# A change to a kernel

A Trainium2 kernel in Tile. Each change is traced through the code before it is run; then its result is given, and at the end why.

## The inputs

From the reference program:

~~~python
D_MODEL = 1024
BATCH = 1
SEQ = 256
DEPTH = 2
HEAD_DIM = 64
MIX_WIDTH = D_MODEL
DIFF_WIDTH = MIX_WIDTH // 2
DIFF_HEADS = DIFF_WIDTH // (2 * HEAD_DIM)
SWA_WIDTH = MIX_WIDTH - DIFF_WIDTH
SWA_Q_HEADS = SWA_WIDTH // HEAD_DIM
SWA_KV_HEADS = 2
SWA_GROUP = SWA_Q_HEADS // SWA_KV_HEADS
WINDOW = 128
BLOCK = 128
D_FF = ((8 * D_MODEL // 3 + 127) // 128) * 128
ROPE_THETA = 10000.0
ALPHA = (2.0 * DEPTH) ** 0.25
BETA = (8.0 * DEPTH) ** -0.25
LN_EPS = 1e-5
RMS_EPS = 1e-5
DQ = DIFF_HEADS * 2 * HEAD_DIM
DK = DIFF_HEADS * 2 * HEAD_DIM
DV = DIFF_HEADS * 2 * HEAD_DIM
SQ = SWA_Q_HEADS * HEAD_DIM
SK = SWA_KV_HEADS * HEAD_DIM
SV = SWA_KV_HEADS * HEAD_DIM
IN_COLS = DQ + DK + DV + SQ + SK + SV
CHUNK = 64
D_A = D_MODEL // 2
S5_H = 16
S5_G = D_A // S5_H
S5_P = 64
DT_MIN = 1e-3
DT_MAX = 1e-1
D_B = D_MODEL - D_A
POOL_WINDOWS = (2, 4, 8, 16)
POOL_GROUPS = len(POOL_WINDOWS)
POOL_C = D_B // POOL_GROUPS
SB_HEADS = 16
SB_HEAD_DIM = D_MODEL // SB_HEADS
TOP_K = 2
def setup_inputs(seed=0):
    out = dict(first_inputs(seed))
    for name, value in second_inputs(seed + 1).items():
        if name != "x":
            out[name + "_2"] = value
    return out
def setup_inputs(seed=0):
    import zlib
    import numpy as np
    out = dict(_drawn_inputs(seed))
    spreads = {}
    factors = {'swa_sink': 8.0,
     's5_lambda_re_2': 8.0,
     's5_b_im_2': 2.894,
     's5_c_re_2': 2.69,
     's5_c_im_2': 3.368,
     'ln_ffn_g_2': 3.963}
    for name, (base, spread) in spreads.items():
        noise = np.random.default_rng([zlib.crc32(name.encode()), seed]).standard_normal(out[name].shape)
        drawn = base * np.exp(spread * noise) if base else spread * noise
        out[name] = jnp.asarray(drawn.astype(out[name].dtype))
    for name, factor in factors.items():
        out[name] = (out[name] * factor).astype(out[name].dtype)
    return out
~~~

## The kernel

This version passes the check below. Parts that the changes do not touch are left out, as marked.

~~~python
import math
from contextlib import ExitStack
import concourse.bass as bass
import concourse.tile as tile
from concourse import mybir
from concourse._compat import with_exitstack
F32 = mybir.dt.float32
F32R = mybir.dt.float32r
BF16 = mybir.dt.bfloat16
I32 = mybir.dt.int32
AF = mybir.ActivationFunctionType
ALU = mybir.AluOpType
AX = mybir.AxisListType
PSUM = bass.MemoryType.PSUM
P = 128
# ... lines 16 to 27 left out
class Ring:
# ... lines 29 to 31 left out
        self.tiles = []
# ... lines 33 to 39 left out
    def pump(self):
        while len(self.tiles) < len(self.loads):
            i = len(self.tiles)
            for q in self.pools:
                while q[2] and q[2][0] in self.done:
                    q[2].pop(0)
# ... lines 46 to 63 left out
class K:
    def __init__(self, ctx, tc, I, consts, out):
        self.tc, self.nc, self.I, self.out = tc, tc.nc, I, out
# ... lines 67 to 70 left out
        self.ua = self.pool(ctx, "ua")
        self.rp = self.pool(ctx, "rp", side="right")
        self.ps = self.pool(ctx, "ps", space=PSUM)
# ... lines 74 to 77 left out
        self.pre = []
# ... lines 79 to 83 left out
    def bank(self, tag="w"):
        return self.ps.tile([P, 512], F32, tag=tag, name="bank_" + tag, bufs=4)
# ... lines 86 to 97 left out
        nc, I, cp = self.nc, self.I, self.cp
# ... lines 99 to 123 left out
    def warm_up(self, n):
        if n == 2:
            self.zeros = self.sp.tile([P, 512], F32, tag="qs", name="zeros", bufs=3)
# ... lines 127 to 130 left out
    def half_consts(self):
        t = self.cp.tile([P, 6, P], BF16, name="hconsts")
        m = self.sp.tile([P, 4, P], F32, tag="qs", name="masks", bufs=3)
# ... lines 134 to 137 left out
    def transposes_in(self, x, tt, between=None):
        nc = self.nc
        for b in range(2):
# ... lines 141 to 149 left out
            if between is not None:
                between = between()
    def plain_transposes_in(self, x, tt, between=None, act=False):
        for b in range(2):
# ... lines 154 to 162 left out
            if between is not None:
                between = between()
# ... lines 165 to 174 left out
    def layer_norm(self, acc, half, row, transposed=True, src=None, done=None, mid=None, xT=None,
                   store=None, over=None):
        nc, x = self.nc, self.x
        V, G = nc.vector, nc.gpsimd
# ... lines 179 to 183 left out
        turn = self.plain_transposes_in if transposed == "plain" else self.transposes_in
# ... lines 185 to 192 left out
        hc = [slice(0, 512), slice(512, 1024)]
        def resid(tt, hs=(0, 1)):
# ... lines 195 to 218 left out
        def scale(tt, between=None):
            for h in range(2):
                if h == 1 and between is not None:
                    between()
# ... lines 223 to 226 left out
        if over is not None:
# ... lines 228 to 236 left out
            if over[4] is not None:
                def between():
# ... lines 239 to 241 left out
                turn(x, 0, between)
                resid(1, (1,))
                stats(1)
            else:
# ... lines 246 to 248 left out
                turn(x, 0, rest, act=True)
                done(0)
                scale(1)
                turn(x, 1)
# ... lines 253 to 257 left out
            done(1, lambda: turn(x, 1))
# ... lines 259 to 268 left out
        if transposed:
            turn(x, 0)
# ... lines 271 to 273 left out
        if transposed:
            turn(x, 1)
        if done is not None:
            done(1)
    def colunit(self, parts, lo_engs=None):
# ... lines 279 to 281 left out
        for i, (sel, src) in enumerate(parts):
# ... lines 283 to 308 left out
    def rowunit(self, src, lo_eng=None, tiles=None, copy=None):
        hi, lo = tiles or [self.sp.tile([P, D], F32R, tag=t, name=t, bufs=2) for t in ("rh", "rl")]
        (copy or self.nc.scalar.copy)(hi, src)
        if isinstance(lo_eng, tuple):
            for e, c in zip(lo_eng, (slice(0, 512), slice(512, 1024))):
# ... lines 314 to 324 left out
    def T(self, acc, st, unit, first, last, tts=(0, 1), hs=(0, 1)):
        sh, sl = st
        hi, lo = unit
        mm = self.nc.tensor.matmul
        for tt in tts:
            a, b = sh[:, tt * P:(tt + 1) * P], sl[:, tt * P:(tt + 1) * P]
            for h in hs:
                cols = slice(512 * h, 512 * h + 512)
                mm(acc[tt][h], a, hi[:, cols], start=first, stop=False)
                mm(acc[tt][h], a, lo[:, cols], start=False, stop=False)
                mm(acc[tt][h], b, hi[:, cols], start=False, stop=last)
# ... lines 336 to 339 left out
        src = lambda c0, n: w_in[:, c0:c0 + n].rearrange("(k p) c -> p k c", p=P)
# ... lines 341 to 361 left out
    def proj_T(self, out, unit, tt, between=None):
        hi, lo = unit
        mm = self.nc.tensor.matmul
        sl = slice(tt * P, tt * P + P)
        for b in range(2):
            for i, x in enumerate((self.xh, self.xl)):
                for k in range(4 * b, 4 * b + 4):
                    mm(out, x[:, k, sl], hi[:, :, k, :], start=(i == k == 0), stop=False)
        if between is not None:
            between()
        for k in range(8):
            mm(out, self.xh[:, k, sl], lo[:, :, k, :], start=False, stop=(k == 7))
    def T_skew(self, acc, sts, units, first, last):
        n = len(units)
        for tt in range(2):
# ... lines 377 to 379 left out
    def ffn_cols(self, i, lo_engs=None, fine=False):
# ... lines 381 to 383 left out
        (ig, G), (iu, U) = self.fch
        cs = slice(hf * P, hf * P + P)
        ks = (slice(0, 4), slice(4, 8)) if fine else (slice(0, 8),)
# ... lines 387 to 402 left out
    def ffn_pre(self):
        def first():
            self.pre = [self.ffn_cols(0, (self.nc.vector, self.nc.gpsimd), True)]
        def second():
            self.pre.append(self.ffn_cols(1, (self.nc.vector, self.nc.gpsimd), True))
        return first, second
    def plain_pre(self):
        def first():
            self.pre = [self.plain_unit((self.nc.vector, self.nc.gpsimd))]
        def second():
            self.pre.append(self.plain_unit((self.nc.vector, self.nc.gpsimd)))
        return first, second
    def head(self, j, between=None):
# ... lines 416 to 418 left out
        self.proj_T(b, self.pre[j], 0, between)
        self.hb.append(b)
    def ffn(self, row, next_pre, hooks={}):
        nc = self.nc
        sp = self.sp
        acc = None
        rows = {}
        queue = []
        new_g = lambda: sp.tile([P, 2, 256], F32R, tag="rt", name="gg", bufs=3)
        new_s = lambda: sp.tile([P, 2, 256], F32, tag="qs", name="sg", bufs=3)
# ... lines 429 to 431 left out
        def down(last=False):
            nonlocal acc
            i, gg = queue.pop(0)
            if acc is None:
                acc = self.new_acc()
            self.T(acc, (gg[:, 0], gg[:, 1]), rows.pop(i), i == 0, last)
            if i + 2 < NF:
                rows[i + 2] = self.ffn_rows(i + 2)
        u = list(self.pre)
        g2 = [new_g() for _ in range(2)]
        tok = {}
        def proj(j, tt):
            b = self.bank()[:, :256]
            self.proj_T(b, u[j], tt)
            return b
        def head(j, tt, b=None):
# ... lines 448 to 454 left out
        def head_tr(j, tt):
            b = self.bank()[:, :P]
            nc.tensor.transpose(b, tok.pop((j, tt)), self.ident)
            split_g(g2[j], slice(tt * P, tt * P + P), b)
# ... lines 459 to 470 left out
        for i in range(2, NF - 1):
# ... lines 472 to 483 left out
            split_g(gg, slice(0, 256), g)
# ... lines 485 to 491 left out
        _, gg = queue.pop()
        before, last = rows.pop(NF - 2), rows.pop(NF - 1)
# ... lines 494 to 529 left out
        self.layer_norm(acc, True, row() if callable(row) else row, done=self.head,
                        over=(no, over1, over2, over3, over4, over5))
# ... lines 532 to 574 left out
        nc, I, cp = self.nc, self.I, self.cp
# ... lines 576 to 588 left out
        nc, G, cp = self.nc, self.nc.gpsimd, self.cp
# ... lines 590 to 630 left out
    def plain_unit(self, lo_engs=None):
# ... lines 632 to 635 left out
        else:
            u = self.colunit([(lambda t, m=m, k=k: t[:, m, k], W[:, m, k])
                              for k in (slice(0, 4), slice(4, 8)) for m in range(2)], lo_engs)
# ... lines 639 to 643 left out
        V, G = self.nc.vector, self.nc.gpsimd
# ... lines 645 to 652 left out
    def mixer_pre(self):
        def first():
            self.pre = [self.plain_unit((self.nc.vector, self.nc.gpsimd))]
        def second():
            self.pre.append(self.sq_unit(0))
# ... lines 658 to 669 left out
    def proj_out(self, b):
        qs = self.sp.tile([P, 2, 256], F32, tag="qs", name="qs", bufs=3)
        self.nc.scalar.copy(qs.rearrange("p m t -> p (m t)"), b)
        return qs
    def rope(self, qs, dst, cos, sin):
# ... lines 675 to 677 left out
        nc.tensor.matmul(rb, self.rotT, qs[:, :m].rearrange("p m t -> p (m t)"), start=True, stop=True)
        t = self.sp.tile([P, 2, 256], F32, tag="rt", name="rt", bufs=3)
        bc = lambda a: a[:, None, :].to_broadcast([P, m, 256])
        nc.gpsimd.tensor_mul(dst, qs[:, :m], bc(cos))
        nc.vector.tensor_mul(t[:, :m], rb.rearrange("p (m t) -> p m t", m=m), bc(sin))
# ... lines 683 to 693 left out
    def swa_scores(self, b):
        nc = self.nc
        outs = [self.bank("acc").rearrange("p (q k) -> p q k", q=2) for _ in range(2)]
        for qt in range(2):
            for kv, sv in enumerate(outs):
                rows = slice(64 * kv, 64 * kv + 64)
# ... lines 700 to 707 left out
        V = nc.vector
# ... lines 709 to 722 left out
    def swa_av(self, b, pts):
        nc = self.nc
        o = self.bank()[:, :256]
        for kb in range(2):
            for kv in range(2):
                cols = slice(64 * kv, 64 * kv + 64)
# ... lines 729 to 732 left out
    def diff_scores(self, h):
        nc = self.nc
        outs = [self.bank("acc").rearrange("p (q k) -> p q k", q=2) for _ in range(2)]
        for qt in range(2):
            for c, sv in enumerate(outs):
                rows = slice(64 * c, 64 * c + 64)
# ... lines 739 to 743 left out
        V = nc.vector
        ps = []
# ... lines 746 to 755 left out
        V.scalar_tensor_tensor(s1, s1, self.neglam[l], s0, op0=ALU.mult, op1=ALU.mult)
# ... lines 757 to 760 left out
    def mixer(self, l, row, next_pre):
# ... lines 762 to 769 left out
        ukv, u0 = self.pre
        GV = (nc.gpsimd, nc.vector)
        qs = lambda: self.sp.tile([P, 2, 256], F32, tag="qs", name="qs", bufs=3)
        tok = {}
        def by_token(j, tt):
            if tt == 0:
                b = self.hb[j]
            else:
                b = self.bank()[:, :256]
                self.proj_T(b, self.pre[j], tt)
# ... lines 780 to 787 left out
        def tr(j, tt, bank):
            t = tok.pop((j, tt))
            for m in range(2 if j else 1):
                nc.tensor.transpose(bank[:, m * 256 + tt * P:m * 256 + tt * P + P], t[:, m * P:m * P + P], self.ident)
        def dvproj(c, unit):
            b = self.bank()
            for tt in range(2):
                self.proj_T(b[:, 256 * tt:256 * tt + 256], unit, tt)
# ... lines 796 to 808 left out
        qkv = qs()
# ... lines 810 to 812 left out
        q0 = qs()
# ... lines 814 to 827 left out
        T_[0] = trs(A_.pop(0))
# ... lines 829 to 832 left out
        self.swa_av(0, T_.pop(0))
        T_[1] = trs(A_.pop(1))
# ... lines 835 to 839 left out
        self.swa_av(1, T_.pop(1))
        T_[2] = trs(A_.pop(2))
# ... lines 842 to 844 left out
        r0 = next(g1)
        dvproj(1, v1)
        self.swa_av(2, T_.pop(2))
        T_[3] = trs(A_.pop(3))
        DA[2] = self.diff_soft(l, 2, self.diff_scores(2))
        DT[0] = self.at_T(DA.pop(0), "pT")
        self.swa_av(3, T_.pop(3))
        DS[3] = self.diff_scores(3)
        r1 = next(g1)
        o = [self.bank() for _ in range(2)]
        def av(h):
            aT = DT.pop(h)
# ... lines 857 to 863 left out
        DT[1] = self.at_T(DA.pop(1), "pT")
        av(0)
        DA[3] = self.diff_soft(l, 3, DS.pop(3))
        self.yl = self.wk.tile([P, 4, 256], F32R, tag="dq", name="yl2")
        av(1)
        DT[2] = self.at_T(DA.pop(2), "pT")
        acc = self.new_acc()
        first(0, r0)
        g2 = self.rows_units()
        r2 = next(g2)
        nc.scalar.preload_act_table_set("silu_and_others")
        av(2)
        DT[3] = self.at_T(DA.pop(3), "pT")
        first(1, r1)
        d01 = self.ring.take()
        pre = [self.in_steps(next_pre[0])]
        pre[0]("copy")
        pre[0]("sub", 0.75, nc.gpsimd)
        r3 = next(g2)
# ... lines 883 to 885 left out
        for qt in range(2):
            ms = self.sm(4, "ms")
            jk = self.wk.tile([P, 512], F32, tag="on", name="on", bufs=2)
# ... lines 889 to 894 left out
            else:
                junk = self.wk.tile([P, P], BF16, tag="onj", name="onj")
                nc.vector.tensor_mul(j4, o4, dsc[:, :, None].to_broadcast([P, 4, P]))
# ... lines 898 to 908 left out
        pre[0]("sub", 1, nc.gpsimd)
        pre[0]("free")
        norm = lambda qt: nc.vector.tensor_mul(*jks[qt], rss[qt][:, :, None].to_broadcast([P, 4, P]))
# ... lines 912 to 915 left out
        def third(tt, hs=(0, 1)):
# ... lines 917 to 933 left out
        pre.append(self.in_steps(next_pre[1]))
# ... lines 935 to 947 left out
        pre[1]("copy")
        pre[1]("sub", 0.5, nc.gpsimd)
# ... lines 950 to 958 left out
        def over3():
            pre[1]("sub", 1, nc.gpsimd)
            pre[1]("free")
        no = lambda: None
        self.layer_norm(acc, False, row, done=self.head, over=(no, over1, over2, over3, over4, no))
# ... lines 964 to 984 left out
    def s5_alloc(self, pool, bp):
        t = lambda shape, name: pool.tile(shape, F32, name=name)
        self.tc_, self.ts_ = (t([P, 16, 64], n) for n in ("s5c", "s5s"))
        self.mt_ = t([P, 4, 4, 64], "s5m")
        self.bp = bp
        bt = [self.s5_b(b, [P, 2, 4, P], f"BT{b}") for b in range(4)]
        self.BT = [[bt[b][:, c] for b in range(4)] for c in range(2)]
# ... lines 992 to 998 left out
        nc, I = self.nc, self.I
# ... lines 1000 to 1013 left out
    def s5_params(self, tp):
        nc = self.nc
        R0, Q0, L, b_re, b_im, c_re, c_im = self.s5raw
        V, G = nc.vector, nc.gpsimd
# ... lines 1018 to 1020 left out
        for t in BD + self.KT + [self.mt_[:, :, :, 0:1]]:
            G.memset(t, 0.0)
        V.tensor_copy(L2.rearrange("n (g s) -> n g s", g=2), L[:, :, None].to_broadcast([16, 2, 64]))
# ... lines 1024 to 1048 left out
        for r in range(4):
            V.tensor_copy(self.mt_[:, r, :, 1:], t1[:, r::4, None].to_broadcast([P, 4, 63]))
        V.tensor_mul(t1, sn, sn)
        V.tensor_scalar(t2, t1, -2.0, 1.0, op0=ALU.mult, op1=ALU.add)
        V.scalar_tensor_tensor(w2, sn, 2.0, cs, op0=ALU.mult, op1=ALU.mult)
        V.tensor_mul(t1, w2, w2)
        V.tensor_scalar(wc, t1, -2.0, 1.0, op0=ALU.mult, op1=ALU.add)
        V.scalar_tensor_tensor(ws, w2, 2.0, t2, op0=ALU.mult, op1=ALU.mult)
# ... lines 1057 to 1076 left out
        while k < 64:
            for j in range(0, k, 32):
# ... lines 1079 to 1081 left out
                W = lambda w: w[:, :, None].to_broadcast([P, 16, n])
# ... lines 1083 to 1097 left out
        def cmul(dr, di, ar, ai, br, bi, u, v, halves=None):
            V.tensor_mul(u, ar, br)
            V.tensor_mul(v, ai, bi)
            for rows, o in (halves or [(slice(0, P), lambda t: t)]):
# ... lines 1102 to 1104 left out
            for rows, o in (halves or [(slice(0, P), lambda t: t)]):
                V.tensor_add(o(di)[rows], u[rows], v[rows])
        def transposed(dst, src, scale=None):
# ... lines 1108 to 1113 left out
                nc.scalar.mul(dst, pt, scale)
        bc16 = lambda a: a[:, :, None].to_broadcast([P, 16, 16])
        u, v = sm("u", [P, 16, 16]), sm("v", [P, 16, 16])
        bb = [[sm(f"bb{i}{c}", [P, 16, 16]) for c in range(2)] for i in range(2)]
        halves = [(slice(0, 64), lambda t: t[:, :, 0:16]), (slice(64, P), lambda t: t[:, :, 16:32])]
        cmul(*bb[0], bc16(fr), bc16(fi), b_re, b_im, u, v)
        yield
        flat = lambda t: t.rearrange("p n h -> p (n h)")
        cds = [tp.tile([P, 4, 2, 64], F32, tag="cd", name=f"cd{c}", bufs=2) for c in range(2)]
        for cd, src in zip(cds, (c_re, c_im)):
            for g in range(2):
                V.tensor_scalar(cd[:, :, g], src, self.gmask[:, g:g + 1], None, op0=ALU.mult)
        yield
        for c, cd in enumerate(cds):
            transposed(flat(self.CT[0][c]), cd.rearrange("p q g s -> p (q g s)"), -1.0 if c else None)
        yield
        def spread(k):
            b, nb = bb[k % 2], bb[(k + 1) % 2]
            for c in range(2):
                for rows, o in halves:
                    V.tensor_copy(o(BD[c])[rows], b[c][rows])
            if k < 3:
                cmul(*nb, bc16(lbr), bc16(lbi), *b, u, v)
        spread(0)
        yield
        for k in range(4):
            for c in range(2):
                transposed(self.BT[c][3 - k].rearrange("p q s -> p (q s)"), flat(BD[c]))
            if k < 3:
                pt = self.bank()[:, :P].rearrange("p (q o) -> p q o", q=4)
                for n in range(16):
                    q, r = divmod(n, 4)
                    for c in range(2):
                        nc.tensor.matmul(pt[32 * r:32 * r + 32, q, :], BD[c][:, n], self.CT[0][c][:, n],
                                         start=(c == 0), stop=(c == 1))
                spread(k + 1)
                for r in range(4):
                    rows = slice(32 * r, 32 * r + 32)
                    V.tensor_copy(self.KT[k][rows, :, rows], pt[rows])
            yield
        bc32 = lambda a: a[:, :, None].to_broadcast([P, 16, 32])
        u, v = (tp.tile([P, 16, 32], F32, tag="cd", name=n_, bufs=2) for n_ in ("u2", "v2"))
        for k in range(3):
            (cr, nci), (c1r, nc1i) = self.CT[k], self.CT[k + 1]
            V.tensor_mul(u, cr, bc32(lbr))
            V.tensor_mul(v, nci, bc32(lbi))
            V.tensor_add(c1r, u, v)
            V.tensor_mul(u, nci, bc32(lbr))
            V.tensor_mul(v, cr, bc32(lbi))
            V.tensor_sub(nc1i, u, v)
            yield
        while True:
            yield
    def ab_loads(self):
        nc, I = self.nc, self.I
        wi, wo = I["ab_w_in_2"][0], I["ab_w_out_2"][0]
        L = []
        for c in range(4):
            L.append(lambda t, c=c: nc.sync.dma_start(
                t.rearrange("p (k c) -> p k c", k=8),
                wi[:, 256 * c:256 * c + 256].rearrange("(k p) c -> p k c", p=P)))
        rows = lambda u: (lambda t: nc.sync.dma_start(
            t.rearrange("p (r c) -> p r c", r=2), wo[256 * u:256 * u + 256, :].rearrange("(r p) c -> p r c", p=P)))
        L.append(rows(2))
        L.append(lambda t: nc.sync.dma_start(
            t.rearrange("p (k c) -> p k c", k=4), I["s5_w_glu_2"][0].rearrange("(k p) c -> p k c", p=P)))
        L += [rows(3), rows(0), rows(1)]
        return L
    def s5_layer(self, wk, sc, projected, row, head, scanned):
        nc = self.nc
        V, G = nc.vector, nc.gpsimd
        mm = nc.tensor.matmul
        uT = wk.tile([P, 4, 4, 64], F32, tag="uT", name="uT")
        vtok = self.sp.tile([P, 2, 512], F32, tag="rl", name="vtok", bufs=2)
        poolw = self.sp.tile([P, 4, P], F32, tag="rl", name="poolw", bufs=2)
        G.dma_start(poolw, self.I["pool_w_2"][0].rearrange("g c d -> c g d"))
        poolm = [self.sp.tile([P, 2, 384], F32, tag="rh", name="poolm", bufs=2) for _ in range(2)]
        for i, t in enumerate(poolm):
            G.dma_start(t.rearrange("p g c -> p (g c)"), self.consts[:, NC0 + 512 + 768 * i:NC0 + 1280 + 768 * i])
        S = [sc.tile([P, 2, 4, 65], F32, name=f"S{i}") for i in range(4)]
# ... lines 1194 to 1211 stand in the diff
                V.tensor_copy(uT[:, 2 * c + m, :, 32 * tt:32 * tt + 32],
                              b[:, m * P:m * P + P].rearrange("p (j b) -> p b j", b=4))
        u_tok(0, 0)
        u_tok(1, 0)
        u_tr(0, 0)
# ... lines 1217 to 1259 stand in the diff
                y = bank[:, q % 2]
                for k in range(3):
                    mm(y[:, k:3], self.KT[k][:, q], uT[:, q, 0:3 - k], start=(k == 0), stop=False)
                for b in range(4):
                    for c in range(2):
                        for r in range(4):
                            n = 4 * q + r
                            s = S[r][:, c, q, b // 3:b // 3 + 64]
                            mm(y[rows_of(r), b], self.CT[(b + 1) % 4][c][:, n], s,
                               start=(b == 3 and c == 0), stop=(b >= 2 and c == 1))
            ybank[h] = bank
        def out_gelu(h):
            qs = (2 * h, 2 * h + 1)
            bank = ybank.pop(h)
            C = math.sqrt(2.0 / math.pi)
            tq = self.sp.tile([P, 2, 256], F32, tag="qs", name="gt", bufs=3)
            ts = [tq[:, i] for i in range(2)]
            for q, t in zip(qs, ts):
                V.scalar_tensor_tensor(yT[:, q], uT[:, q].rearrange("p b j -> p (b j)"), self.dcol[:, q:q + 1],
                                       bank[:, q % 2].rearrange("p b j -> p (b j)"), op0=ALU.mult, op1=ALU.add)
                nc.scalar.activation(t, yT[:, q], AF.Square)
                nc.scalar.activation(t, t, AF.Copy, scale=0.044715 * C, bias=C)
            yield
            for q, t in zip(qs, ts):
                V.tensor_mul(t, t, yT[:, q])
                nc.scalar.activation(t, t, AF.Tanh)
            yield
            for q, t in zip(qs, ts):
                V.scalar_tensor_tensor(yT[:, q], t, 1.0, yT[:, q], op0=ALU.add, op1=ALU.mult)
                nc.scalar.copy(yh[:, q], yT[:, q])
            yield
            for q in qs:
                V.tensor_sub(yl[:, q], yT[:, q], f(yh[:, q]))
            for q in qs:
                G.tensor_scalar(yT[:, q], yT[:, q], 0.25, None, op0=ALU.mult)
            yield
        yT, pT = (self.s5_b(i, [P, 4, 256], n) for i, n in ((0, "yT"), (3, "pT")))
        ph, pl = (self.s5_b(i, [P, 4, 256], n, F32R) for i, n in ((1, "ph"), (2, "pl")))
        def vproj(c, tt):
            b = self.bank("acc")[:, :256]
            self.proj_T(b, vu[c], tt)
            nc.scalar.copy(vtok[:, tt, 256 * c:256 * c + 256], b)
        def pooled(g):
            b = self.bank("acc")[:, :256]
            M = poolm[g // 2][:, g % 2]
            cs = slice(P * g, P * g + P)
            mm(b, vtok[:, 0, cs], M[:, 0:256], start=True, stop=False)
            mm(b[:, P:256], vtok[:, 1, cs], M[:, 256:384], start=False, stop=True)
            nc.scalar.copy(pT[:, g], b)
        def poolproj(g):
            b = self.bank("acc")[:, :256]
            mm(b, poolw[:, g], pT[:, g], start=True, stop=True)
            nc.scalar.activation(ph[:, g], b, AF.Copy, scale=self.pscale[:, g:g + 1])
            pbank[g] = b
        def poolrest(g):
            V.scalar_tensor_tensor(pl[:, g], pbank.pop(g), self.pscale[:, g:g + 1], f(ph[:, g]),
                                   op0=ALU.mult, op1=ALU.subtract)
        acc = None
        def trow(r):
            nonlocal acc
            acc = acc or self.new_acc()
            self.T(acc, (ph[:, r], pl[:, r]), rows.pop(r), r == 0, False)
        rows = {}
        def rowsplit(r, eng):
            if r % 2 == 0:
                rows["W"] = self.ring.take()
            i, W = rows["W"]
# ... lines 1327 to 1359 stand in the diff
        self.ucount = 1
# ... lines 1361 to 1380 stand in the diff
        oh = wk.tile([P, 4, 256], F32R, tag="uT", name="goh")
        ol = self.s5_b(3, [P, 4, 256], "gol", F32R)
        for mp in range(2):
            b = self.bank()
            for m in range(2):
                o = b[:, m * 256:m * 256 + 256]
                for k in range(4):
                    cs = slice((2 * mp + m) * P, (2 * mp + m) * P + P)
                    mm(o, gu[0][:, k, cs], yh[:, k], start=(k == 0), stop=False)
                    mm(o, gu[0][:, k, cs], yl[:, k], start=False, stop=False)
                    mm(o, gu[1][:, k, cs], yh[:, k], start=False, stop=(k == 3))
            th = self.sp.tile([P, 512], F32, tag="qs", name="th", bufs=3)
            nc.scalar.activation(th, b, AF.Tanh, scale=0.25)
            yv = yT[:, 2 * mp:2 * mp + 2]
            V.scalar_tensor_tensor(yv.rearrange("p m t -> p (m t)"), th, 1.0, yv.rearrange("p m t -> p (m t)"),
                                   op0=ALU.add, op1=ALU.mult)
            for m in range(2):
                il = lambda t: t[:, 2 * mp + m].rearrange("p (j b) -> p b j", b=4)
                src = yT[:, 2 * mp + m].rearrange("p (b j) -> p b j", b=4)
                nc.scalar.copy(il(oh), src)
                V.tensor_sub(il(ol), src, f(il(oh)))
            if mp == 0:
                i23, W = self.ring.take()
                units.append(self.rowunit(W[:, 0:D], (V, G), [self.s5_b(t, [P, D], n, F32R)
                                                              for t, n in ((1, "phr"), (2, "plr"))]))
            else:
                un = [t.rearrange("p m k c -> p (m k c)")[:, :D] for t in self.upools[1]()]
                units.append(self.rowunit(W[:, D:2 * D], (V, G), un))
                self.ring.free(i23)
        head.pre()
        def part(q, tt, h):
            self.T(acc, (oh[:, q], ol[:, q]), units[q], False, q == 3, (tt,), (h,))
        for q in range(2):
            for h in range(2):
                part(q, 0, h)
        for h in range(2):
            for q in (2, 3):
                part(q, 0, h)
        def over1():
            for q in range(4):
                for h in range(2):
                    part(q, 1, h)
        no = lambda: None
        self.layer_norm(acc, False, row, "plain", done=head.done,
                        over=(no, over1, no, no, None, no, head.mid))
    def moe_consts(self):
        nc, I, cp = self.nc, self.I, self.cp
        self.rw = cp.tile([P, 8, 16], F32, name="rw")
        nc.gpsimd.dma_start(self.rw, I["router_w_2"].rearrange("(k p) e -> p k e", p=P))
        self.rbias = cp.tile([P, 16], F32, name="rbias")
        nc.gpsimd.dma_start(self.rbias, dram(I["router_bias_2"], 0, [[0, P], [1, 16]]))
    def w13_load(self, l, e, name, kh):
        w = self.I[name][l, e]
        return lambda t: self.nc.sync.dma_start(
            t.rearrange("p (k c) -> p k c", k=4), w.rearrange("(p k) c -> p k c", k=8)[:, 4 * kh:4 * kh + 4])
    def w2_load(self, l, e, fh):
        w = self.I["moe_w2_2"][l, e]
        return lambda t: self.nc.sync.dma_start(
            t.rearrange("p (k c) -> p k c", k=2), w.rearrange("(p k) c -> p k c", k=4)[:, 2 * fh:2 * fh + 2])
    def w2_half_load(self, l, es, h):
        def load(t):
            for i, e in enumerate(es):
                self.nc.sync.dma_start(
                    t[:, D * i:D * i + D].rearrange("p (k c) -> p k c", k=2),
                    self.I["moe_w2_2"][l, e].rearrange("(p k) c -> p k c", k=4)[:, 2:4, 512 * h:512 * h + 512])
        return load
    def pair_loads(self, l, pr, last=False):
        es = (2 * pr, 2 * pr + 1)
        L = [self.w13_load(l, e, n, kh) for n in ("moe_w1_2", "moe_w3_2") for kh in range(2) for e in es]
        if last:
            L += [self.w2_load(l, e, 0) for e in es] + [self.w2_half_load(l, es, h) for h in range(2)]
        else:
            L += [self.w2_load(l, e, fh) for fh in range(2) for e in es]
        return L
    def ple_loads(self, l):
        nc, I = self.nc, self.I
        wp, wg = I["ple_w_proj_2"][l], I["ple_w_gate_2"][l]
        def proj(t):
            nc.sync.dma_start(t[:, :2 * D].rearrange("p (k c) -> p k c", k=2), wp.rearrange("(k p) c -> p k c", p=P))
        return [proj] + [lambda t, c=c: nc.sync.dma_start(
# ... lines 1461 to 1465 left out
        before = {2: ple[2], 3: ple[3], 4: ple[4]}
# ... lines 1467 to 1475 left out
    def moe_head(self, l):
        nc = self.nc
        mm = nc.tensor.matmul
        class H:
# ... lines 1480 to 1484 left out
            def pre(h):
# ... lines 1486 to 1491 left out
            def proj(h, tt, halves=(0, 1)):
# ... lines 1493 to 1497 left out
                for i in halves:
                    c, op = slice(512 * i, 512 * i + 512), self.bank()
                    out.append((c, op))
                    for k in range(2):
                        mm(op, h.pT[:, k, tt * P:tt * P + P], h.pw[:, k, c], start=(k == 0), stop=(k == 1))
# ... lines 1503 to 1510 left out
            def logits(h, tt, ks):
                t = slice(tt * P, tt * P + P)
                for k in ks:
                    mm(h.rb[:, t], self.rw[:, k], self.xT[:, k, t], start=(k == 0), stop=(k == 7))
            def scores(h, tt):
                t = slice(tt * P, tt * P + P)
# ... lines 1517 to 1540 left out
    def route(self, wk):
        nc = self.nc
        V = nc.vector
        t = lambda name, n=32: wk.tile([P, n], F32, name="r_" + name)
        sc, sel = t("sc"), t("sel")
        nc.scalar.copy(sc, self.mh.sb)
        e16 = lambda a: a.rearrange("p (t e) -> p t e", t=2)
        yield
        V.tensor_add(e16(sel), e16(self.mh.sb), self.rbias[:, None, :].to_broadcast([P, 2, 16]))
# ... lines 1550 to 1552 left out
        for i, o in ((0, 0), (1, 3), (2, 5)):
            V.tensor_add(sums[:, :, o:o + 3 - i], v4[:, :, i + 1:], v4[:, :, i:i + 1].to_broadcast([P, 8, 3 - i]))
# ... lines 1555 to 1569 left out
        V.scalar_tensor_tensor(vm.rearrange("p (g e) -> p g e", g=8), og[:, :, None].to_broadcast([P, 8, 4]), -1e30,
# ... lines 1571 to 1578 left out
        mm = nc.tensor.matmul
        mm(pb[:, 0:16], self.lowstrict16, mask[:, 0:16], start=True, stop=True)
        mm(pb[:, 16:32], self.ones16, mask[:, 0:16], start=True, stop=False)
        mm(pb[:, 16:32], self.lowstrict16, mask[:, 16:32], start=False, stop=True)
        mm(pb[:, 32:48], self.ones16, mask[:, 0:16], start=True, stop=False)
        mm(pb[:, 32:48], self.ones16, mask[:, 16:32], start=False, stop=True)
# ... lines 1585 to 1592 left out
        def gates():
            V.tensor_mul(gate, sc, mask)
# ... lines 1595 to 1608 left out
        src = self.x[:, :, k::8]
# ... lines 1610 to 1612 left out
    def gather(self, wk, q, early=None):
        nc = self.nc
        oh = wk.tile([P, 2, 4, 64], F32R, tag="oh", name="oh", bufs=2)
        es = slice(4 * q, 4 * q + 4)
        for tt in range(2):
            nc.vector.tensor_tensor(oh[:, tt], self.iota64[:, None, :].to_broadcast([P, 4, 64]),
                                    self.pos[:, tt, es, None].to_broadcast([P, 4, 64]), op=ALU.is_equal)
# ... lines 1620 to 1642 left out
    def pair_up(self, wk, pr, ga, get):
# ... lines 1644 to 1660 left out
        for tt in range(2):
# ... lines 1662 to 1668 left out
        for e in range(2):
            rows, c = slice(64 * e, 64 * e + 64), 128 + 2 * pr + e
# ... lines 1671 to 1677 left out
    def pair_down(self, wk, up, get, last=False):
# ... lines 1679 to 1685 left out
        def products():
# ... lines 1687 to 1704 left out
            for h in range(2):
                cs = slice(512 * h, 512 * h + 512)
# ... lines 1707 to 1710 left out
    def combine(self, acc, dn, first, last):
        yh, yl, ohT = dn
        for h in range(2):
            for tt in range(2):
                cs = slice(512 * h, 512 * h + 512)
# ... lines 1716 to 1718 left out
    def gate_unit(self, between=None):
        nc = self.nc
        cs = slice(256 * self.gates, 256 * self.gates + 256)
# ... lines 1722 to 1725 left out
        for tt in range(2):
            if tt == 1 and between is not None:
                between()
# ... lines 1729 to 1742 left out
    def moe(self, l, wk, load_row, last=False, done=None, tail=None):
# ... lines 1744 to 1746 left out
        next(steps)
        nc.scalar.preload_act_table_set("silu_and_others")
        rests = [h.proj(1)] if h.fill else [h.proj(0, (1,)), h.proj(1)]
        next(steps)
# ... lines 1751 to 1753 left out
        gate = self.gate_unit(lambda: next(steps))
        next(steps)
        gn = self.gather(wk, 0, early)
        next(gn)
        ga = next(gn)
        gate()
        next(steps)
        acc = None
        up, dn, gn = None, None, None
        for pr in range(9):
# ... lines 1764 to 1770 left out
            if prev is not None:
# ... lines 1772 to 1775 left out
                if gn is not None:
                    next(gn)
                dn = down()
                if gn is not None:
                    ga, gn = next(gn), None
# ... lines 1781 to 1788 left out
    def moe_rest(self, l, wk):
# ... lines 1790 to 1792 left out
        with tc.If(n > 64):
            with tc.For_i(0, 3, 1):
                nc.vector.tensor_scalar(self.pos, self.pos, -64.0, None, op0=ALU.add)
                for pr in range(8):
                    loads = iter(self.pair_loads(l, pr))
                    n_get = [0]
                    def get():
                        t = self.ua.tile([P, 2048], F32, tag=("ch", "cl")[n_get[0] % 2], name="ow")
                        n_get[0] += 1
                        next(loads)(t)
# ... lines 1803 to 1807 left out
                    for tt in range(2):
                        for h in range(2):
                            b = self.bank()
                            cs = slice(512 * h, 512 * h + 512)
# ... lines 1812 to 1829 left out
    def sb_head(self, tt):
# ... lines 1831 to 1854 left out
        self.pre = [None, unit]
# ... lines 1856 to 1860 left out
    def sb_layer(self, wk, sc, projected, row, head, scored):
        nc = self.nc
        V, G = nc.vector, nc.gpsimd
        mm = nc.tensor.matmul
        v = sc.tile([P, 2, D], F32, name="sbv")
        yh = wk.tile([P, 8, 256], F32R, name="sbyh")
        yl = wk.tile([P, 8, 256], F32R, name="sbyl")
        units = self.pre
        def vproj(c, tt):
            b = self.bank()[:, :256]
            self.proj_T(b, units[c], tt)
# ... lines 1872 to 1882 left out
        def qk(unit, scale):
# ... lines 1884 to 1886 left out
            t = sc.tile([P, 2, 256], F32, tag="qk", name="qk", bufs=6)
            nc.scalar.activation(t.rearrange("p m t -> p (m t)"), b, AF.Copy, scale=scale)
            return t
        def scores(q, k, m):
            zs = [self.bank("acc") for _ in range(2)]
            rows = [slice(64 * e, 64 * e + 64) for e in range(2)]
            for e, z in enumerate(zs):
                mm(z[:, 0:256], k[rows[e], m, 0:P], q[rows[e], m, :], start=True, stop=True)
            for e, z in enumerate(zs):
                mm(z[:, 256:384], k[rows[e], m, P:256], q[rows[e], m, P:256], start=False, stop=True,
                   skip_group_check=True)
            As = [sc.tile([P, 384], F32, tag="za", name="za", bufs=3) for _ in range(2)]
            sps = [sc.tile([P, 384], F32, tag="zs", name="zs", bufs=4) for _ in range(2)]
            for z, a, sp in zip(zs, As, sps):
# ... lines 1901 to 1903 left out
                V.scalar_tensor_tensor(sp, z[:, 0:384], 0.0, a, op0=ALU.max, op1=ALU.add)
                d = sp.rearrange("p (b t) -> p b t", b=3)[:, 0:3:2]
                G.tensor_mul(d, d, self.lowstrict[:, None, :].to_broadcast([P, 2, P]))
            return list(zip(zs, sps))
        def weights(z, sp):
            acc = dict(start=False, skip_group_check=True)
            mm(z[:, 0:P], self.ident16, self.cmask, stop=False, **acc)
            mm(z[:, 256:384], self.ident16, self.cmask, stop=False, **acc)
            mm(z[:, 0:384], self.negtri, sp, stop=False, **acc)
            mm(z[:, P:256], self.negones, sp[:, 256:384], stop=True, **acc)
            w = sc.tile([P, 384], F32, tag="zw", name="zw", bufs=4)
            nc.scalar.activation(w, z[:, 0:384], AF.Exp)
            return w
        def av(o, ws, p):
            parts = [(o[64 * e:64 * e + 64], w, slice(P * p + 64 * e, P * p + 64 * e + 64)) for e, w in enumerate(ws)]
            for oe, w, cols in parts:
                mm(oe[:, :], v[:, 0, cols], w[:, 0:256], start=True, stop=False)
            for oe, w, cols in parts:
                mm(oe[:, P:256], v[:, 1, cols], w[:, 256:384], start=False, stop=True)
# ... lines 1923 to 1925 left out
        def step3(p):
            o = self.bank()[:, :256]
            av(o, ws.pop(p), p)
            nc.scalar.copy(yh[:, p, :], o)
            V.tensor_sub(yl[:, p, :], o, f(yh[:, p, :]))
        def advance(n):
            for _ in range(n):
# ... lines 1933 to 1936 left out
                if 1 <= p < 9:
                    ws[p - 1] = [weights(*zp) for zp in zs.pop(p - 1)]
# ... lines 1939 to 1973 left out
        acc = self.new_acc()
# ... lines 1975 to 1985 left out
        head.pre()
# ... lines 1987 to 2001 left out
def build(ctx, tc, I, consts, out):
# ... lines 2003 to 2030 left out
    with ExitStack() as c1:
        ub = k.pool(c1, "ub")
        k.upools = [A, k.unit_pool(ub)]
        k.sp = k.pool(c1, "sp")
        with ExitStack() as cr, ExitStack() as c2:
# ... lines 2036 to 2042 left out
            k.pre = [k.ffn_cols(0, fine=True)]
            k.pre.append(k.ffn_cols(1, fine=True))
# ... lines 2045 to 2054 left out
            step = lambda: next(tables)
# ... lines 2056 to 2062 left out
        s5p = k.pool(c4, "s5p", side="right")
        k.s5_alloc(s5p, k.pool(c1, "s5b"))
        with ExitStack() as c3:
# ... lines 2066 to 2068 left out
            k.ffn(rows(1, 2), k.plain_pre(), {i: lambda: next(steps) for i in range(2, 20)})
        with ExitStack() as c2:
            wk = k.pool(c2, "s5w")
            sc = k.pool(c4, "s5s", side="right")
# ... lines 2073 to 2076 left out
            k.s5_layer(wk, sc, unit_slots(n_moe0), k.load_ln(I["ln_mix_g_2"][0], I["ln_mix_b_2"][0]), k.moe_head(0), scanned)
# ... lines 2078 to 2094 left out
    with ExitStack() as c1:
        k.upools = [A, k.unit_pool(k.pool(c1, "ub2"))]
        k.sp = k.pool(c1, "sps")
# ... lines 2098 to 2100 left out
        sc = k.pool(c5, "sbs", side="right")
# ... lines 2102 to 2104 left out
        k.sb_layer(wk, sc, unit_slots(None), k.load_ln(I["ln_mix_g_2"][1], I["ln_mix_b_2"][1]), k.moe_head(1), scored)
# ... lines 2106 to 2148 left out
def kernel(**inputs):
# ... lines 2150 to 2156 left out
    given = {name: inputs[name] for name in _INS}
# ... lines 2158 to 2171 left out
~~~

## The check

Each version is built for the chip and then run in the instruction-level simulator with its race detector on. The run must end, and the outputs must be finite and agree with the reference within bounds. A version can fail by a data race, a semaphore race, a deadlock, NaN or inf, wrong values, a read of memory that it has not written, or a refusal by the build. The simulator fills memory that was never written with NaN and refuses most reads of bytes that still belong to an earlier tile. Tile gives a tile its slot at its first write; tiles of one tag take their slots in the order in which the code first writes them, while other ready work may be reordered; a deadlock over slots is found when the kernel is built. The race detector takes semaphore waits and drains, with what follows from them, as order. Queue order serves between TensorE's matmuls and transposes, except in the row-tile case below; on another engine it does not order a compute instruction's write after an earlier compute instruction's read, whatever the distance. It also counts as data races, when nothing orders them, two engines on one PSUM bank and 32-partition quadrant, reads included; two matmuls from different row tiles of one tiling mode into one bank and quadrant; and two Pool instructions in which different Q7 cores both read or both write the same 16 partitions, the cores being counted from each operand's start partition. A wait on an engine's compute instruction covers its earlier compute instructions. Most reads of SBUF or PSUM bytes last written under another tensor's name are refused, padding included.

## Change 1, to the kernel above

~~~diff
--- before.py
+++ after.py
@@ -1194,18 +1194,18 @@
         for s in S:
             G.memset(s[:, :, :, 0:1], 0.0)
         ut = {}
-        def u_tok(c, tt):
+        def u_tok(c, tt, between=None):
             if tt == 0:
                 b = self.hb[c]
             else:
                 b = self.bank()[:, :256]
-                self.proj_T(b, self.pre[c], tt)
+                self.proj_T(b, self.pre[c], tt, between)
             t = self.sp.tile([P, 256], F32, tag="qs", name="utok", bufs=3)
             nc.scalar.copy(t, b)
             ut[c, tt] = t
         def u_tr(c, tt):
             t = ut.pop((c, tt))
-            b = self.bank()[:, :256]
+            b = self.bank("acc")[:, :256]
             for m in range(2):
                 nc.tensor.transpose(b[:, m * P:m * P + P], t[:, m * P:m * P + P], self.ident)
             for m in range(2):
@@ -1217,43 +1217,48 @@
         u_tok(0, 1)
         u_tr(1, 0)
         vu = [self.plain_unit((V, G))]
-        u_tok(1, 1)
-        u_tr(0, 1)
-        u_tr(1, 1)
+        u_tok(1, 1, lambda: u_tr(0, 1))
         vu.append(self.plain_unit((G, V)))
         xb, st, ybank, pbank = {}, {}, {}, {}
         rows_of = lambda r: slice(32 * r, 32 * r + 32)
-        def inputs():
+        def inputs(h):
             for r in range(4):
-                xb[r] = self.bank().rearrange("p (c q j) -> p c q j", q=4, c=2)
-            for q in range(4):
+                xb[r] = self.bank()[:, :256].rearrange("p (c q j) -> p c q j", q=2, c=2)
+            for i in range(2):
+                q = 2 * h + i
                 for c in range(2):
                     for b in range(4):
                         for r in range(4):
-                            mm(xb[r][:, c, q], self.BT[c][b][rows_of(r), q], uT[rows_of(r), q, b],
+                            mm(xb[r][:, c, i], self.BT[c][b][rows_of(r), q], uT[rows_of(r), q, b],
                                start=(b == 0), stop=(b == 3))
-        def turn(src, r):
-            bc = lambda t: t[:, None, r::4, :].to_broadcast([P, 2, 4, 64])
-            p = self.sp.tile([P, 2, 4, 64], F32, tag="rt", name="s5p", bufs=3)
-            q = sc.tile([P, 2, 4, 64], F32, tag="s5q", name="s5q", bufs=2)
+        parts = {}
+        def half_tile(pool, tag, bufs, r):
+            if r % 2 == 0:
+                parts[tag] = pool.tile([P, 2, 2, 2, 64], F32, tag=tag, name=tag + "s", bufs=bufs)
+            return parts[tag][:, r % 2]
+        def turn(src, h, r):
+            bc = lambda t: t[:, None, 8 * h + r:8 * h + 8:4, :].to_broadcast([P, 2, 2, 64])
+            p = half_tile(self.sp, "rt", 3, r)
+            q = half_tile(sc, "s5q", 2, r)
             V.tensor_mul(p, src, bc(self.tc_))
             V.tensor_mul(q, src, bc(self.ts_))
             return p, q
-        def turned_in(r):
-            p, q = turn(xb.pop(r), r)
-            v = st[r] = self.sp.tile([P, 2, 4, 64], F32, tag="qs", name="s5v", bufs=3)
+        def turned_in(h, r):
+            p, q = turn(xb.pop(r), h, r)
+            v = st[r] = half_tile(self.sp, "qs", 3, r)
             G.tensor_add(v[:, 0], p[:, 0], q[:, 1])
             G.tensor_sub(v[:, 1], p[:, 1], q[:, 0])
-        def scan(r):
+        def scan(h, r):
             z = st.pop(r)
+            qs = slice(2 * h, 2 * h + 2)
             for c in range(2):
                 flat = z[:, c].rearrange("p q j -> p (q j)")
-                V.tensor_tensor_scan(flat, self.mt_[:, r].rearrange("p q j -> p (q j)"), flat, 0.0,
+                V.tensor_tensor_scan(flat, self.mt_[:, r, qs].rearrange("p q j -> p (q j)"), flat, 0.0,
                                      op0=ALU.mult, op1=ALU.add)
-            p, q = turn(z, r)
+            p, q = turn(z, h, r)
             s = S[r]
-            G.tensor_sub(s[:, 0, :, 1:], p[:, 0], q[:, 1])
-            G.tensor_add(s[:, 1, :, 1:], p[:, 1], q[:, 0])
+            G.tensor_sub(s[:, 0, qs, 1:], p[:, 0], q[:, 1])
+            G.tensor_add(s[:, 1, qs, 1:], p[:, 1], q[:, 0])
         def outputs(h):
             bank = self.bank().rearrange("p (q b j) -> p q b j", q=2, b=4)
             for q in (2 * h, 2 * h + 1):
@@ -1327,33 +1332,38 @@
             rows[r] = self.rowunit(W[:, r % 2 * D:r % 2 * D + D], eng)
             if r % 2 == 1:
                 self.ring.free(i)
-        inputs()
-        turned_in(0)
+        def scans(h):
+            for r in range(4):
+                turned_in(h, r)
+            for r in range(4):
+                scan(h, r)
+        inputs(0)
+        u_tr(1, 1)
         vproj(0, 0)
-        turned_in(1)
-        scan(0)
+        scans(0)
+        inputs(1)
         vproj(0, 1)
-        turned_in(2)
-        scan(1)
         vproj(1, 0)
         nc.scalar.preload_act_table_set("sigmoid_and_others")
-        turned_in(3)
-        scan(2)
+        scans(1)
+        outputs(0)
         vproj(1, 1)
         projected()
-        scan(3)
         yhl = self.xp.tile([P, 2, 4, 256], F32R, tag="xl", name="gyhl")
         yh, yl = yhl[:, 0], yhl[:, 1]
         for g in range(4):
             pooled(g)
         for g in range(4):
             poolproj(g)
+        ge, ge1 = out_gelu(0), out_gelu(1)
+        next(ge)
         for g in range(4):
             poolrest(g)
-        outputs(0)
+        next(ge)
+        outputs(1)
         head.load(self.sp, "rt", 3)
         rowsplit(0, V)
-        outputs(1)
+        next(ge)
         scanned()
         rowsplit(1, V)
         gi, GW = self.ring.take()
@@ -1361,20 +1371,16 @@
         gu = self.colunit([(lambda t: t.rearrange("p m k c -> p (m k c)"), GW)], (G,))
         self.ring.free(gi)
         gu = [t.rearrange("p m k c -> p (m k c)").rearrange("p (k c) -> p k c", k=4) for t in gu]
-        ge, ge1 = out_gelu(0), out_gelu(1)
-        next(ge)
+        next(ge1)
         trow(0)
         rowsplit(2, V)
+        next(ge)
         next(ge1)
         trow(1)
         rowsplit(3, V)
-        next(ge)
         next(ge1)
-        next(ge)
         next(ge1)
         trow(2)
-        next(ge)
-        next(ge1)
         trow(3)
         g = self.rows_units()
         units = [next(g), next(g)]
~~~

### Trace

1. Hunks in order.
- `u_tok` takes `between` and hands it to `proj_T`. `u_tr` draws its PSUM bank from tag "acc" instead of "w" (4 slots each).
- `u_tr(0, 1)` runs inside `u_tok(1, 1)`. `u_tr(1, 1)` moves to after `inputs(0)`.
- `inputs(h)` covers two q values and uses 256 columns of each of four "w" banks.
- `half_tile` packs r and r+1 into one tile of tags "rt", "s5q" or "qs". `turn`, `turned_in` and `scan` take h.
- The main sequence becomes inputs(0), u_tr(1,1), scans(0), inputs(1), scans(1), outputs(0), with vproj calls between.
- `out_gelu` steps are moved earlier, `outputs(1)` and `head.load` are shifted, and the old `next` calls are rearranged.

2. `between` inside `proj_T`: could the transposes disturb an open accumulation? The projection's group is open in `b = self.bank()[:, :256]`, a "w" bank. The transposes go to `self.bank("acc")[:, :256]`, a different live tile and so a different bank. The Trainium skill's PSUM page confines what a start flag clears to the bank it writes, so the open group keeps its bits. The token operand `ut[0, 1]` was written by `u_tok(0, 1)` earlier, so the pop finds it.

3. Is uT complete before `inputs(0)`? That call reads `uT[rows_of(r), q, b]` for q = 0, 1 and all 64 columns. `u_tr(c, tt)` writes `uT[:, 2 * c + m, :, 32 * tt:32 * tt + 32]`, so q = 0, 1 need (0,0) and (0,1). Both are traced before. q = 2, 3 need (1,0) and (1,1); `u_tr(1, 1)` stands before `inputs(1)`. No unwritten column is read, and `outputs` comes later still.

4. "acc" slots. u_tr takes one at a time, and each is released by its `V.tensor_copy` pair. Earlier accumulators of the ffn are read in a layer norm traced before this function. vproj takes one and releases it by the scalar copy. pooled does likewise. `poolproj` keeps four banks in `pbank` until `poolrest`. The inserted `next(ge)` between them touches only the "w" bank in `ybank[0]`, so nothing asks for a fifth "acc" slot. `new_acc` in `trow(0)` follows all `poolrest` calls. The cycle that looked possible is absent.

5. "w" slots. Before `inputs(0)`, the hb banks and the u_tok banks are freed by `nc.scalar.copy(t, b)`. `inputs(0)` takes four. `turned_in(0, r)` reads xb[r] twice on Vector, and nothing else reads it. `inputs(1)` takes four again, traced after `scans(0)`, whose Vector reads free the old ones. `outputs(0)` needs a slot after `scans(1)` has read xb[0]. `outputs(1)` takes another, and the GLU banks come after gelu. Each demand has its release traced ahead of it.

6. Row tiles in `inputs`. Row tile r writes only `xb[r]`, its own bank, so the four concurrent row tiles never share one. Within bank r the order is i, c, b: four matmuls finish one 64-column group before the next group's start clears the bits. Clearing removes bits, not data, so the finished columns stay. Reuse of a bank by another row tile in `inputs(1)` sits behind the Vector reads of the old tile, which themselves followed its matmuls.

7. Indices in `turn`. The slice is `8 * h + r:8 * h + 8:4`. h=0, r=0 gives 0, 4; h=0, r=3 gives 3, 7; h=1, r=3 gives 11, 15. These are n = 4q + r for q = 2h, 2h+1, as `outputs` uses. Shapes: `[P, 1, 2, 64]` broadcasts to `[P, 2, 2, 64]`, matching xb[r] (2·2·64 = 256 columns) and the half tile.

8. `scan`. `self.mt_[:, r, qs]` flattens to 128, as does `z[:, c]`. The first column of each 64-run of mt_ is zero (`self.mt_[:, :, :, 0:1]` is memset), so the state restarts at every q, and cutting the chain at q = 2 loses nothing. Stores go to `s[:, 0, qs, 1:]` for both h, covering q 0..3. Column 0 comes from the memset. The S columns that `outputs(0)` reads, q = 0, 1, come from `scans(0)`.

9. `half_tile` and `parts`: can an odd r pick up a stale tile? In `scans(h)`, r runs 0,1,2,3 through turned_in, then 0..3 through scan. Each even r makes new "rt" and "s5q" tiles and the next odd r uses them. "qs" is asked for only in turned_in, so r=1 and r=3 pair rightly, and `st[r]` keeps its own view. The tile holds 512 fp32 values, the old size, so no space growth.

10. Slot order. s5q (2): tiles for r01 and r23; scan's first needs the r01 tile of turned_in, read by Gpsimd adds traced before. rt (3): the same, with more room. qs (3): utok(1,1) is freed by u_tr(1,1) ahead of `scans(0)`. Then A, B; C takes the third, D takes A's after scan(0, 0..1), gt0 takes B's, gt1 takes C's after scan(1, 0..1). `head.load` into "rt" follows all turns. No writer waits on a reader traced later.

11. Slots of BT and xl. yT, ph, pl and pT take the slots of BT0 to BT3 by the index passed to `s5_b`. Their first writes (`pooled`, `poolproj`, `poolrest`, `next(ge)`) follow `inputs(1)`, the last BT reader. The body of `s5_b` is left out. `yh` takes tag "xl" with its first write in gelu step three, after `vproj(1, 1)`, the last printed reader of xl. goh takes "uT" after ge1's first step, the last reader of uT.

12. Generator counts. ge: after poolproj, after poolrest, after rowsplit(0), after rowsplit(2), giving four. ge1: before trow(0), after the last next(ge), and twice after rowsplit(3), giving four. Each generator has four yields, so neither stops short nor raises StopIteration. `yh` exists before step three. `ybank[0]` is set before ge starts and `ybank[1]` before ge1. The last `yl` and yT scaling precede the GLU matmuls.

13. Tables and hidden callbacks. Tanh in gelu follows the `sigmoid_and_others` preload; the Trainium skill's ScalarE page lists tanh in that set. `projected()` still follows vproj(1,1), and `scanned()` still follows `outputs(1)`, the last reader of S, KT and CT. Their bodies are left out. rowsplit(0) still follows pooled and poolproj, so rh and rl slots are free; rowsplit(2) follows trow(0).

14. Weighing: no fault found. The riskiest new access is `inputs(0)` reading uT with `u_tr(1, 1)` not yet issued; the line `q = 2 * h + i` closes it, since only q = 0, 1 are read. Next is the packed tile reuse, closed by `if r % 2 == 0`. The remaining doubt lies in slot pressure around left-out callbacks. The forecast is that the version passes.

Verdict before the run: it passes the check (chance of passing: 86 in 100).

### Result

The version passed the check. It also gave the right result on a Trainium2 chip.

## Why change 1 passed

A near version deadlocked:

~~~text
DeadlockException: Deadlock detected!
Tile ring_11356 (needed by I-11357, InstDMACopy from kernel.py::1175) is waiting for a slot of tag 'ch' of pool 'ua' (bufs=1); all of that tag's slots are held by unit_10879.
Tile bank_w_11007 (needed by I-11008, InstMatmult from kernel.py::1210) is waiting for a slot of tag 'w' of pool 'ps' (bufs=4); all of that tag's slots are held by bank_w_10939, bank_w_10940, bank_w_10941, bank_w_10942.
If the tiles on a line above must be live at the same time, raise bufs= for their tag or give some of them another tag.
  line 2174, in kernel: with _tile.TileContext(nc) as tc:
~~~

From that version to this one:

~~~diff
--- before.py
+++ after.py
@@ -1206,5 +1206,5 @@
         def u_tr(c, tt):
             t = ut.pop((c, tt))
-            b = self.bank()[:, :256]
+            b = self.bank("acc")[:, :256]
             for m in range(2):
                 nc.tensor.transpose(b[:, m * P:m * P + P], t[:, m * P:m * P + P], self.ident)
~~~

The easiest break was the bank that `u_tr(1, 1)` asks for right after `inputs(0)`. `inputs(0)` fills all four "w" slots with `xb[r]`, whose readers, the `V.tensor_mul` pairs in `scans(0)`, stand later in the code. `b = self.bank("acc")[:, :256]` draws the transposes' bank from the other tag, where its need does not depend on those readers.

The near version differs only there, with `self.bank()`. Its message names an `InstMatmult` needing `bank_w_11007`, with all four "w" slots held by `bank_w_10939` to `bank_w_10942`. The ids fit: the four tiles are followed by 2·2·4·4 = 64 matmuls, 10943 to 11006, so 11007 is the next bank, that of `u_tr(1, 1)`.

The rule is the message's: a tile waits while every slot of its tag is held. Why the later multiplies could not go first is not printed; likely the transpose's own `V.tensor_copy` precedes them on Vector, closing the loop. The `ch` wait on `unit_10879` is likely a consequence, since the unit is freed only by later projections.

The trace in hindsight. The forecast was right. Step 4 decided it, counting `u_tr` under "acc", and step 5 found every remaining "w" demand behind its release. Neither said that a "w" bank for `u_tr(1, 1)` would meet four held `xb` banks, and step 14 ranked the early `uT` read as riskiest instead. Recounted: 0, 4 and 11, 15 in step 7, 512 values in step 9, four `next` calls per generator in step 12. Steps 11 and 13 lean on left-out bodies (`s5_b`, `projected`, `scanned`), and step 4 on the unprinted `new_acc`; the pass settles these slot doubts for the build and the simulator, and the chip run gave the right result.

To carry over. When a block that takes a PSUM bank is moved to just after code that fills all slots of a tag, check whether the holders' readers stand later, and whether the moved block draws from that same tag.
